# A change to a kernel

A Trainium2 kernel in raw Bass for eight cores. Each change is traced through the code before it is run; then its result is given, and at the end why.

## The inputs

From the reference program:

~~~python
D_MODEL = 2048
BATCH = 4
SEQ = 2048
DEPTH = 1
HEAD_DIM = 64
ATTN_HEADS = D_MODEL // 128
KV_HEADS = ATTN_HEADS // 4
Q_DIM = ATTN_HEADS * HEAD_DIM
KV_DIM = KV_HEADS * HEAD_DIM
WINDOW = 128
ATTN_BLOCK = 128
ROPE_THETA = 10000.0
D_INNER = D_MODEL
SSM_HEAD_DIM = 64
SSM_HEADS = D_INNER // SSM_HEAD_DIM
SSM_GROUPS = 4
D_STATE = 128
CONV_WIDTH = 4
CHUNK = 128
CONV_DIM = D_INNER + 2 * SSM_GROUPS * D_STATE
FFN_HIDDEN = -(-(8 * D_MODEL) // (3 * 256)) * 256
PLE_DIM = 256
IN_DIM = Q_DIM + 2 * KV_DIM + D_INNER + CONV_DIM + SSM_HEADS + 2 * D_MODEL
NORM_EPS = 1e-6
SSM_NORM_EPS = 1e-5
def setup_inputs(seed: int = 0) -> dict:
    key = jax.random.key(seed)
    ks = jax.random.split(key, 24)
    L = DEPTH
    ones_noise = lambda k, shape: 1.0 + 0.05 * jax.random.normal(k, shape, jnp.float32)
    dt0 = jnp.exp(jax.random.uniform(ks[5], (L, SSM_HEADS), jnp.float32, np.log(1e-3), np.log(1e-1)))
    return {
        "x": jax.random.normal(ks[0], (BATCH, SEQ, D_MODEL), jnp.float32),
        "p": jax.random.normal(ks[1], (DEPTH, BATCH, SEQ, PLE_DIM), jnp.float32),
        "positions": jnp.tile(jnp.arange(SEQ, dtype=jnp.int32)[None], (BATCH, 1)),
        "g_mix": ones_noise(ks[2], (L, D_MODEL)),
        "w_in": _dense(ks[3], (L, D_MODEL, IN_DIM), D_MODEL),
        "conv_w": _dense(ks[4], (L, CONV_WIDTH, CONV_DIM), CONV_WIDTH),
        "conv_b": 0.02 * jax.random.normal(ks[6], (L, CONV_DIM), jnp.float32),
        "dt_bias": dt0 + jnp.log(-jnp.expm1(-dt0)),
        "a_log": jnp.log(jax.random.uniform(ks[7], (L, SSM_HEADS), jnp.float32, 1.0, 16.0)),
        "d_skip": ones_noise(ks[8], (L, SSM_HEADS)),
        "g_ssd": ones_noise(ks[9], (L, D_INNER)),
        "sinks": 0.5 * jax.random.normal(ks[10], (L, ATTN_HEADS), jnp.float32),
        "w_attn_br": _dense(ks[11], (L, Q_DIM, D_MODEL), Q_DIM),
        "w_ssd_br": _dense(ks[12], (L, D_INNER, D_MODEL), D_INNER),
        "w_o": _dense(ks[13], (L, D_MODEL, D_MODEL), D_MODEL),
        "g_ffn": ones_noise(ks[14], (L, D_MODEL)),
        "w_gate": _dense(ks[15], (L, D_MODEL, FFN_HIDDEN), D_MODEL),
        "w_up": _dense(ks[16], (L, D_MODEL, FFN_HIDDEN), D_MODEL),
        "w_down": _dense(ks[17], (L, FFN_HIDDEN, D_MODEL), FFN_HIDDEN),
        "g_ple": ones_noise(ks[18], (L, D_MODEL)),
        "w_ple_gate": _dense(ks[19], (L, D_MODEL, D_MODEL), D_MODEL),
        "w_ple_proj": _dense(ks[20], (L, PLE_DIM, D_MODEL), PLE_DIM),
        "g_final": ones_noise(ks[21], (D_MODEL,)),
    }
~~~

## The kernel

This version passes the check below. Parts that the changes do not touch are left out, as marked.

~~~python
import math
import numpy as np
from contextlib import ExitStack
import concourse.bass as bass
import concourse.mybir as mybir
from concourse.bass_utils import run_bass_kernel_spmd
F32 = mybir.dt.float32
BF16 = mybir.dt.bfloat16
I32 = mybir.dt.int32
ALU = mybir.AluOpType
AF = mybir.ActivationFunctionType
AX = mybir.AxisListType
D = 2048
KC = 16
# ... lines 15 to 51 left out
class Banks:
    def __init__(self, banks, full, free):
        self.banks, self.full, self.free = banks, full, free
        self.n = 0
        self.at = {}
        self.given = {k: 0 for k in free}
        self.frees = []
        self.bk = {}
        self.fresh = 0
    def use(self, banks):
        self.banks, self.fresh = banks, self.n
    def claim(self, key, by):
        u = self.n
        self.n += 1
        assert key not in self.at, key
        self.given[by] += 1
        self.at[key] = u
        self.frees.append((by, self.given[by]))
        before = None
        if u - self.fresh >= len(self.banks):
            who, value = self.frees[u - len(self.banks)]
            before = (self.free[who], value)
        self.bk[key] = self.banks[(u - self.fresh) % len(self.banks)]
        return self.bk[key], before
    def bank(self, key):
        return self.bk[key]
    def filled(self, key):
        return self.at[key] + 1
    def freed(self, key):
        return self.frees[self.at[key]][1]
class Count:
    def __init__(self, sem):
        self.sem, self.n = sem, 0
    def up(self, ins):
        ins.then_inc(self.sem, 1)
        self.n += 1
        return self.n
# ... lines 89 to 103 left out
CONV_BLOCKS = [b for g in range(4) for b in (4 * g, 4 * g + 1, 4 * g + 2, 4 * g + 3, 16 + g, 20 + g)]
# ... lines 105 to 116 left out
def build(NT):
    TK = NT * 128
    MW = min(512, TK)
    NG = TK // MW
# ... lines 121 to 143 left out
    with st:
        AW = 53000
        A = Arena(st.enter_context(nc.sbuf_tensor("arena", [128, AW], F32))[:], AW)
        pb = [st.enter_context(nc.psum_tensor("pb%d" % i, [128, 512], F32)) for i in range(8)]
        def sem(name):
            return st.enter_context(nc.semaphore(name))
        cst = A.lo_alloc([128, CST_W], F32)
        def C(name, a=None, b=None):
            o, w = CST[name]
            if a is None:
                return cst[:, o:o + w]
            return cst[:, o + a:o + b]
# ... lines 156 to 163 left out
        UT = A.lo_alloc([128, KC, TK], BF16)
# ... lines 165 to 221 left out
        rstd = A.lo_alloc([128, TK], F32)
# ... lines 223 to 226 left out
        conv_m = conv_buffers()
        HI_C = A.hi
        A.hi = m
        szb = [A.alloc([128, MW], F32) for _ in range(4)]
# ... lines 231 to 278 left out
        s_end = {x: sem("stage_end_" + x) for x in ("pe", "act", "dve", "pool")}
# ... lines 280 to 282 left out
        s_acc_act = sem("acc_free_act")
        s_acc_dve = sem("acc_free_dve")
# ... lines 285 to 303 left out
        s_dve = sem("dve_step")
# ... lines 305 to 313 left out
        s_pt_act = sem("att_probs_t_free")
# ... lines 315 to 321 left out
        s_halo = sem("conv_halo")
        s_conv = sem("conv_done")
        s_silu = sem("conv_silu")
        s_dd = sem("ssd_sums")
        s_ee = sem("ssd_exp")
        s_dd_act = sem("ssd_decay_free")
        s_mb = sem("ssd_tokens")
        s_mb_dve = sem("ssd_tokens_free_dve")
        s_yr = sem("ssd_out")
        s_yr_act = sem("ssd_out_free_act")
        s_yr_dve = sem("ssd_out_free_dve")
        s_tk = sem("ssd_b_copied")
        s_mt = sem("ssd_mt")
# ... lines 335 to 340 stand in the diff
        s_sq = sem("z_square")
        s_mg = sem("merge_done")
        s_h = [sem("h_landed%d" % m) for m in range(KC)]
        s_p = sem("p_landed")
# ... lines 345 to 354 left out
        s_out = sem("out_stored")
        acc = Banks(pb[0:4], s_acc, {"act": s_acc_act, "dve": s_acc_dve})
        aux = Banks(pb[4:7], s_aux, {"act": s_aux_act, "dve": s_aux_dve})
        stb = Banks(pb[7:8], s_st, {"dve": s_st_dve})
# ... lines 359 to 365 stand in the diff
        CH = {}
        LAST = []
        rope_units = {"p": [(b, 0) for b in range(2)],
                      "k": [(b, tg) for b in range(2) for tg in range(NG)],
                      "q": [(hp, tg) for hp in range(8) for tg in range(NG)]}
        ROPE0 = {"p": 0, "k": 2, "q": 2 + 2 * NG}
        conv_p_units = [(blk, tg) for tg in range(NG) for blk in (0, 1)] + [(blk, tg) for blk in CONV_BLOCKS if 2 <= blk < 20 for tg in range(NG)]
        conv_p_blocks = [b for b, tg in conv_p_units if tg == 0]
        conv_m_blocks = CONV_BLOCKS
        conv_m_units = [(blk, tg) for blk in conv_m_blocks for tg in range(NG)]
# ... lines 376 to 391 left out
        CONV0 = {"p": 0, "m": 20}
        zunits = [(fb, tg) for fb in range(12) for tg in range(NG)] + [(fb, tg) for tg in range(NG) for fb in range(12, 16)]
        NX, NZ = len(conv_m_units), len(zunits)
        T0 = 14
        NSQ = 8 * NT
# ... lines 397 to 407 stand in the diff
        DTM = {"raw": 1, "a": 2, "cum": 4, "cs": 5, "sub": 6, "exp": 7, "mul": 8}
        quarter = lambda what, pc: [(what, pc, cb, tg) for cb in range(2) for tg in range(NG)]
        MERGE = ([u for pc in range(4) for what in ("gs", "sb") for u in quarter(what, pc)]
                 + [u for pc in range(4) for what in ("ga", "ab") for u in quarter(what, pc)]
                 + [u for pc in range(4, 8) for what in ("ga", "ab", "gs", "sb") for u in quarter(what, pc)])
        NQUAD = 4 * NT
        assert MERGE[NQUAD + 4][0] == "ab"
# ... lines 415 to 424 left out
        def barrier(e, me, k):
            e.drain().then_inc(s_end[me], 1)
            all_ended(e, k)
        def all_ended(e, k):
            for x in ("pe", "act", "dve", "pool"):
                e.wait_ge(s_end[x], k)
        with nc.Block() as block:
            @block.tensor
            def _(e):
# ... lines 434 to 447 left out
                def proj(key, by, wb, cb, nk, src, tg):
                    bk = claim(acc, key, by)
                    for k in range(nk):
                        ins = e.matmul(out=bk[:, 0:MW], lhsT=wb[:, k, cb * 128:(cb + 1) * 128],
                                       rhs=(src[k][:, tg * MW:(tg + 1) * MW] if src is MG else src[:, k, tg * MW:(tg + 1) * MW]), start=(k == 0), stop=(k == nk - 1))
                    ins.then_inc(s_acc, 1)
# ... lines 454 to 470 left out
                def xbc(tag, n, units, src):
                    blk, tg = units[n]
# ... lines 473 to 523 left out
                def s1_tokens(s):
                    g, c = s // NT, s % NT
                    cs = slice(c * 128, (c + 1) * 128)
                    if c == 0:
                        e.wait_ge(s_silu, 5 * (g + 1))
                    bk = claim(aux, ("s1", s), "dve")[:].bitcast(BF16)
                    for i in range(4):
                        e.transpose(out=bk[:, i * 128:(i + 1) * 128], in_=XBX_p[g % 2][:, i, cs], identity=identb)
                    e.transpose(out=bk[:, 512:640], in_=XBB_p[:, g % 2, cs], identity=identb).then_inc(s_aux, 1)
                def s1_state(s):
                    g, c = s // NT, s % NT
                    bk = claim(stb, ("s1", g), "dve") if c == 0 else stb.bank(("s1", g))
                    e.wait_ge(s_aux_dve, aux.freed(("s1", s)))
                    e.matmul(out=bk[:, 0:512], lhsT=Btok_p[s % NS1], rhs=xw_p[s % NS1], start=(c == 0), stop=(c == NT - 1)).then_inc(s_s1, 1)
                def gate_proj(i):
                    fb, tg = zunits[i]
# ... lines 540 to 546 stand in the diff
                    g, c, q = ssd_at(u)
                    cs = slice(c * 128, (c + 1) * 128)
                    if c == 0:
                        e.wait_ge(s_silu, CONV0["m"] + 6 * (g + 1))
                    bk = claim(mbb, ("tk", u), "dve")
                    bt = bk[:].bitcast(BF16)
                    for i in range(4):
                        e.transpose(out=bt[:, i * 128:(i + 1) * 128], in_=XBX[:, 4 * g + i, cs], identity=identb)
                    e.transpose(out=bt[:, 512:640], in_=XBB[:, g, cs], identity=identb)
                    e.matmul(out=bk[:, 384:512], lhsT=XBB[:, g, cs], rhs=XBB[:, 4 + g, cs], start=True, stop=True).then_inc(s_mb, 1)
# ... lines 557 to 565 left out
                def ssd_state(u):
# ... lines 567 to 569 left out
                    e.wait_ge(s_mb_dve, mbb.freed(("tk", u)))
                    e.matmul(out=bk[:, 0:512], lhsT=Btok[k % 3], rhs=xw[k % 3], start=True, stop=True).then_inc(s_yr, 1)
                def ssd_out(u):
                    g, c, q = ssd_at(u)
                    cs = slice(c * 128, (c + 1) * 128)
                    bk = claim(yrb, ("y", u), "dve")
                    e.wait_ge(s_mt, u + 1)
                    e.wait_ge(s_mb_dve, mbb.freed(("tk", u - q)))
# ... lines 578 to 583 left out
                    ins.then_inc(s_yr, 1)
# ... lines 585 to 596 left out
                for t in range(TICKS):
# ... lines 598 to 622 left out
                    if t == MN_WIDE:
                        e.wait_ge(s_mrd, 1)
                        for tg in range(NG):
                            bk = claim(aux, ("mrs", tg), "act")
                            for ti in range(TPG):
                                i = tg * TPG + ti
                                ins = e.matmul(out=bk[:, ti * 128:(ti + 1) * 128], lhsT=C("ones"), rhs=rsd[:, i, :], start=True, stop=True)
                            ins.then_inc(s_aux, 1)
                    if t - 3 in S1_TICK:
                        s1_state(S1_TICK[t - 3][0] * NT + S1_TICK[t - 3][1])
                    if t in S1_TICK:
# ... lines 634 to 640 stand in the diff
                    if t < NX:
                        xbc("m", t, conv_m_units, UT)
                    elif t < NX + NZ:
                        gate_proj(t - NX)
                    if t == DTM["cum"]:
                        e.wait_ge(s_dt1, 6)
                        bk = claim(yrb, "cum", "act")
                        for ti in range(NT):
                            e.matmul(out=bk[:, ti * 64:ti * 64 + 32], lhsT=C("tri"), rhs=dtv_m[:, 1, ti, :], start=True, stop=True)
                            ins = e.matmul(out=bk[:, ti * 64 + 32:ti * 64 + 64], lhsT=C("ones"), rhs=dtv_m[:, 1, ti, :], start=True, stop=True)
                        ins.then_inc(s_yr, 1)
                    if 0 <= u - 4 < NSQ:
                        ssd_out(u - 4)
                    if 0 <= u - 3 < NSQ and ssd_at(u - 3)[2] == 0 and ssd_at(u - 3)[1] < NT - 1:
                        ssd_state(u - 3)
                    if 0 <= u < NSQ:
                        if u == 0:
                            e.wait_ge(s_dt1, 7)
# ... lines 659 to 665 stand in the diff
                    e.matmul(out=bk[:, 0:512].rearrange("p (h k) -> p h k", h=2), lhsT=identb, rhs=bc(amaskb[min(j, 1)].unsqueeze(1), [128, 2, 256]), start=True, stop=False)
                    for i in range(2):
                        ins = e.matmul(out=bk[:, i * 256:(i + 1) * 256], lhsT=QT[hh * 64:(hh + 1) * 64, 4 * b + 2 * half + i, j * 128:(j + 1) * 128],
                                       rhs=KT[hh * 64:(hh + 1) * 64, b, j * 128:j * 128 + 256], start=False, stop=(i == 1))
                    ins.then_inc(s_sc, 1)
                def probs_by_key(n):
                    bk = claim(ptb, n, "act")[:].bitcast(BF16)
# ... lines 673 to 677 left out
                def att_out(n):
                    j, b, hh = quads[n]
                    bk = claim(pvb, n, "act")
                    e.wait_ge(s_pt_act, ptb.freed(n))
                    for kb in range(2):
# ... lines 683 to 688 stand in the diff
                                              "gs": ("w_in", OFF_GS, KC, UT, "act"), "sb": ("w_ssd_br", 0, KC, XBX, "dve")}[what]
                    if cb == 0 and tg == 0:
# ... lines 691 to 702 stand in the diff
                        probs_by_key(t - 2)
                    if 0 <= t - 3 < NQUAD:
                        att_out(t - 3)
                    if cb == 1 and tg == NG - 1:
                        end_chunk(ci)
                barrier(e, "pe", 3)
                acc.use(pb[0:6])
                aux.use(pb[6:8])
                for pc in range(8):
                    wo, ci = chunk(("wo", pc), "w_o", 0, KC, pc * 256, (pc + 1) * 256)
                    for cb in range(2):
                        for tg in range(NG):
                            proj(("wo", pc * 2 + cb, tg), "dve", wo, cb, KC, MG, tg)
                    end_chunk(ci)
                def hsum(n, tg):
# ... lines 718 to 722 left out
                    e.matmul(out=bk[:, 0:MW], lhsT=C("ones"), rhs=ssum[:, tg, :], start=True, stop=True).then_inc(s_aux, 1)
                for gi, (ch0, gch) in enumerate(FGROUPS):
# ... lines 725 to 737 left out
                    for cp in range(4):
                        wdn, ci = chunk(("down", gi, cp), "w_down", ch0, ch0 + gch, cp * 512, (cp + 1) * 512)
                        e.wait_ge(s_acc_dve, acc.freed(("up", gi, gch // 2 - 1, 1, NG - 1)))
# ... lines 741 to 749 left out
                for i in range(NU + 2):
                    if i < NU:
                        m, tg = hunits_out[i]
                        pc = m // 2
                        if pc not in wpg and pc < 4:
                            wpg[pc], _ = chunk(("pg", pc), "w_ple_gate", 0, KC, pc * 256, (pc + 1) * 256)
                        elif pc not in wpg:
                            e.wait_ge(s_wx[pc - 4], 16)
# ... lines 758 to 809 left out
            def _(e):
                step = Count(s_act)
# ... lines 812 to 828 left out
                def evac(tag, n, bufs):
                    blk, tg = (conv_p_units if tag == "p" else conv_m_units)[n]
# ... lines 831 to 837 left out
                def silu(tag, blk, bufs):
                    b = CONV0[tag] + (conv_p_blocks if tag == "p" else conv_m_blocks).index(blk)
                    if tag == "m":
                        dst = XBX[:, blk, :] if blk < 16 else XBB[:, blk - 16, :]
                    else:
                        dst = XBX_p[blk // 4 % 2][:, blk % 4, :] if blk < 16 else XBB_p[:, blk % 2, :]
                        if blk >= 18:
                            e.wait_ge(s_aux, aux.filled(("s1", (blk - 18) * NT + NT - 1)))
                        elif blk >= 8 and blk < 16:
                            e.wait_ge(s_aux, aux.filled(("s1", (blk // 4 - 2) * NT + NT - 1)))
                    e.wait_ge(s_conv, b + 1)
                    e.activation(out=dst, in_=bufs[1][b % 2], func=AF.Silu, bias=C("convb", blk, blk + 1)).then_inc(s_silu, 1)
# ... lines 850 to 867 left out
                for t in range(TICKS):
# ... lines 869 to 888 left out
                    elif d[0] == "h":
                        key = ("h", d[1])
                        e.wait_ge(s_acc, acc.filled(key))
                        e.activation(out=halo[:, d[1], 0:3], in_=acc.bank(key)[:, 1:4], func=AF.Copy).then_inc(s_acc_act, 1)
# ... lines 893 to 901 left out
                    if t == DT_TICK + 1:
# ... lines 903 to 905 left out
                        e.activation(out=dtv_p[:, 0, :, :], in_=dtv_p[:, 4, :, :], func=AF.Ln, bias=C("one")).then_inc(s_dt2, 1)
# ... lines 907 to 919 left out
                barrier(e, "act", 1)
                def ssd_copies(u):
# ... lines 922 to 924 left out
                    if k >= 3 and ssd_at(u - 6)[1] < NT - 1:
                        e.wait_ge(s_yr, yrb.filled(("st", u - 6)))
# ... lines 927 to 935 left out
                def ssd_exp_in(u):
# ... lines 937 to 942 left out
                    e.wait_ge(s_ee, u + 1)
                    for i in range(4):
                        o = bk[:, i * 128:(i + 1) * 128]
# ... lines 946 to 952 stand in the diff
                        e.wait_ge(s_sq, i - 3)
# ... lines 954 to 960 stand in the diff
                        e.wait_ge(s_zs, i - 1)
                    e.activation(out=sqb[i % 2], in_=szb[i % 4], func=AF.Square).then_inc(s_sq, 1)
                for t in range(XT):
                    u = t - T0
                    if 0 <= u - 1 < NSQ:
# ... lines 966 to 968 left out
                    if 0 <= u - 2 < NSQ:
                        ssd_exp_in(u - 2)
                    if 0 <= u - 6 < NSQ and ssd_at(u - 6)[2] == 0 and ssd_at(u - 6)[1] < NT - 1:
                        g = ssd_at(u - 6)[0]
                        e.wait_ge(s_yr_dve, yrb.freed(("st", u - 6)))
                        e.wait_ge(s_yr, yrb.filled(("y", u - 5)))
                        e.activation(out=Sbf[:, g, :], in_=S32[:, g, :], func=AF.Copy).then_inc(s_sb, 1)
                    if t - 1 in V_TICK:
# ... lines 977 to 989 stand in the diff
                        e.wait_ge(s_dt2, 5)
                        e.activation(out=dtv_m[:, 0, :, :], in_=dtv_m[:, 7, :, :], func=AF.Ln, bias=C("one")).then_inc(s_dt2, 1)
                    if t == DTM["cs"]:
                        e.wait_ge(s_yr, yrb.filled("cum"))
                        cc = yrb.bank("cum")[:, 0:NT * 64].rearrange("p (t c) -> p t c", t=NT)
                        e.activation(out=dtv_m[:, 4, :, :], in_=cc[:, :, 0:32], func=AF.Copy).then_inc(s_dt2, 1)
                        e.activation(out=dtv_m[:, 3, :, :], in_=cc[:, :, 32:64], func=AF.Copy).then_inc(s_yr_act, 1)
                    if t == DTM["exp"]:
# ... lines 998 to 1002 left out
                barrier(e, "act", 2)
                def exps(n):
# ... lines 1005 to 1008 left out
                    for i in range(4):
                        ins = e.activation(out=sc[n % 2][:, i, :], in_=sct.bank((n, i // 2))[:, i % 2 * 256:(i % 2 + 1) * 256], func=AF.Exp, scale=0.125,
                                           bias=a_[:, 1, i:i + 1], accum_out=a_[:, 2, i:i + 1])
# ... lines 1012 to 1014 left out
                def probs_copy(n):
                    e.wait_ge(s_pt, ptb.filled(n))
                    if n >= 2:
                        e.wait_ge(s_pv, n - 1)
                    e.activation(out=PT[n % 2].rearrange("p h b q -> p (h b q)"), in_=ptb.bank(n)[:].bitcast(BF16), func=AF.Copy).then_inc(s_pt_act, 1)
# ... lines 1020 to 1025 left out
                for t, (what, pc, cb, tg) in enumerate(MERGE):
                    if 0 <= t - 3 < NQUAD:
                        probs_copy(t - 3)
                    if 0 <= t - 4 < NQUAD:
                        att_copy(t - 4)
                    if 0 <= t - 1 < NQUAD:
# ... lines 1032 to 1038 stand in the diff
                        continue
                    if (cb, tg) in taken:
                        e.wait_ge(s_acc_dve, acc.freed(taken[(cb, tg)]))
                    e.wait_ge(s_acc, acc.filled(key))
                    e.activation(out=th[cb * NG + tg], in_=acc.bank(key)[:, 0:MW], func=AF.Tanh, scale=0.5).then_inc(s_acc_act, 1)
                barrier(e, "act", 3)
                def square(n, u, ready):
# ... lines 1046 to 1050 left out
                    e.activation(out=sq[i % 2], in_=H[:, m, tg * MW:(tg + 1) * MW], func=AF.Square, scale=D ** -0.5).then_inc(s_hq, 1)
                def root(n, tgs=range(NG)):
                    for tg in tgs:
                        key = ("hs", n, tg)
                        e.wait_ge(s_aux, aux.filled(key))
                        e.activation(out=rsH[:, tg, :], in_=aux.bank(key)[:, 0:MW], func=AF.Sqrt, bias=C("epsn")).then_inc(s_aux_act, 1)
# ... lines 1057 to 1059 left out
                for gi, (ch0, gch) in enumerate(FGROUPS):
                    for pp in range(gch // 2):
                        if gi == 0 and pp == 0:
                            root(0)
                        for cb in range(2):
                            for tg in range(NG):
                                e.wait_ge(s_gn, i + 1)
                                if i >= 2 * NG:
                                    e.wait_ge(s_acc_dve, acc.freed(("up",) + before + (cb, tg)))
                                e.activation(out=sgf[cb][tg], in_=acc.bank(("gate", gi, pp, cb, tg))[:, 0:MW], func=AF.Silu).then_inc(s_acc_act, 1)
# ... lines 1070 to 1077 left out
                for i in range(NU + 3):
                    if i < NU:
                        e.wait_ge(s_gn, GU + i + 1)
                        if i >= 4:
                            e.wait_ge(s_acc_dve, acc.freed(("pp",) + hunits_out[i - 4]))
                        e.activation(out=sgp[i % 4], in_=acc.bank(("pg",) + hunits_out[i])[:, 0:MW], func=AF.Sigmoid).then_inc(s_acc_act, 1)
                    if i >= 3:
# ... lines 1085 to 1088 left out
                        e.activation(out=sq[(i - 3) % 2], in_=H[:, m, tg * MW:(tg + 1) * MW], func=AF.Square, scale=D ** -0.5).then_inc(s_hq, 1)
# ... lines 1090 to 1093 left out
            def _(e):
                step = Count(s_dve)
                def chain(ins):
                    step.up(ins)
                    e.wait_ge(s_dve, step.n)
                def angles(bufs, cosv, sinv):
# ... lines 1100 to 1105 left out
                    for dst, shift in ((sinv, 0.0), (cosv, math.pi / 2.0)):
# ... lines 1107 to 1115 left out
                        chain(e.tensor_scalar(out=kq, in0=dst, scalar1=-math.pi, scalar2=2.0 * math.pi, op0=ALU.is_lt, op1=ALU.mult))
                        chain(e.tensor_tensor(out=dst, in0=dst, in1=kq, op=ALU.add))
                        e.tensor_scalar(out=dst, in0=dst, scalar1=math.pi, scalar2=-math.pi, op0=ALU.min, op1=ALU.max).then_inc(s_ang, 1)
                def rope(tag, u, dst, cosv, sinv):
# ... lines 1120 to 1124 left out
                    e.tensor_tensor(out=r1[:, 0:ncols], in0=acc.bank(key)[:, 0:ncols], in1=cosv, op=ALU.mult).then_inc(s_acc_dve, 1)
                    e.wait_ge(s_aux, aux.filled(rkey))
                    e.tensor_tensor(out=r2[:, 0:ncols], in0=aux.bank(rkey)[:, 0:ncols], in1=sinv, op=ALU.mult).then_inc(s_aux_dve, 1)
# ... lines 1128 to 1139 stand in the diff
                        e.wait_ge(s_halo, b + 1)
                    if b - 2 >= CONV0[tag]:
                        e.wait_ge(s_silu, b - 1)
                    chain(e.tensor_scalar(out=o, in0=p[:, 0:TK], scalar1=cw(0), scalar2=None, op0=ALU.mult))
                    for j in range(1, 4):
                        ins = e.scalar_tensor_tensor(out=o, in0=p[:, j:j + TK], scalar=cw(j), in1=o, op0=ALU.mult, op1=ALU.add)
                        if j < 3:
                            chain(ins)
                        else:
                            ins.then_inc(s_conv, 1)
                e.wait_ge(s_cst, 16)
                for dst, name in ((identb, "ident"), (rotmb, "rotm"), (trib, "tri"), (amaskb[0], "amask0"), (amaskb[1], "amask")):
                    e.tensor_copy(out=dst, in_=C(name)).then_inc(s_cstb, 1)
                e.tensor_scalar(out=nsink, in0=C("sinks"), scalar1=-1.0, scalar2=None, op0=ALU.mult).then_inc(s_cstb, 1)
# ... lines 1154 to 1157 left out
                for q in range(NQ):
                    e.wait_ge(s_aux_act, aux.freed(("ps", q)))
                    e.reciprocal(out=rsq[q % 2], in_=rsq[q % 2]).then_inc(s_rq, 1)
                    e.wait_ge(s_rq, q + 1)
                    for k in range(KC):
                        ins = e.scalar_tensor_tensor(out=UTp[:, k, q * 256:(q + 1) * 256], in0=(xq + xq2)[q][:, k, :], scalar=C("gmix", k, k + 1), in1=rsq[q % 2], op0=ALU.mult, op1=ALU.mult)
# ... lines 1164 to 1171 left out
                for t in range(TICKS):
# ... lines 1173 to 1185 left out
                    if S1_TICK.get(t - 4, (0, 0))[1] == NT - 1:
                        g = S1_TICK[t - 4][0]
                        e.wait_ge(s_s1, NT * (g + 1))
                        e.tensor_scalar(out=S32[:, g, :], in0=stb.bank(("s1", g))[:, 0:512], scalar1=C("flag"), scalar2=None, op0=ALU.mult).then_inc(s_st_dve, 1)
                    if t in MN_MUL:
                        q, half = MN_MUL[t]
                        e.wait_ge(s_aux_act, aux.freed(("mrs", q * 256 // MW)))
                        e.wait_ge(s_mxg, 2 * q + half + 1)
                        ins = e.tensor_tensor(out=UT[:, 8 * half:8 * half + 8, q * 256:(q + 1) * 256], in0=xq[q % 2][:, 8 * half:8 * half + 8, :],
# ... lines 1195 to 1202 left out
                    if t == DT_TICK + 1:
                        key = ("dt", "p")
                        e.wait_ge(s_acc, acc.filled(key))
                        raw = acc.bank(key)[:, 0:NT * 32].rearrange("p (t h) -> p t h", t=NT)
                        e.tensor_tensor(out=dtv_p[:, 4, :, :], in0=raw, in1=bc(C("dtb").unsqueeze(1), [128, NT, 32]), op=ALU.add).then_inc(s_acc_dve, 1)
                        e.wait_ge(s_acc_dve, acc.freed(key))
# ... lines 1209 to 1212 left out
                    if t == DT_TICK + 5:
                        e.wait_ge(s_dt2, 3)
                        e.wait_ge(s_aux_act, aux.freed(("cum", "p")))
# ... lines 1216 to 1221 left out
                    if t == MN_DIAG:
                        e.wait_ge(s_msq, NT + 1)
                        chain(e.reciprocal(out=rsc[:, 2, :], in_=rsc[:, 1, :]))
                        e.tensor_tensor(out=rsd, in0=bc(C("ident").unsqueeze(1), [128, NT, 128]), in1=bc(rsc[:, 2, :].unsqueeze(2), [128, NT, 128]), op=ALU.mult).then_inc(s_mrd, 1)
                rope_unit(open_rope[1], open_rope[2])
                barrier(e, "dve", 1)
                v = lambda i: dtv_m[:, i, :, :]
                def ssd_by_token(u):
# ... lines 1230 to 1233 left out
                    if k >= 3:
                        e.wait_ge(s_yr, yrb.filled(("y", u - 5)))
                    e.tensor_tensor(out=xd[k % 3].rearrange("p (h d) -> p h d", h=8), in0=src, in1=bc(dtv_m[:, 0, c, 8 * g:8 * g + 8].unsqueeze(2), [128, 8, 64]), op=ALU.mult)
                    e.tensor_tensor(out=xw[k % 3].rearrange("p (h d) -> p h d", h=8), in0=src, in1=bc(dtv_m[:, 6, c, 8 * g:8 * g + 8].unsqueeze(2), [128, 8, 64]), op=ALU.mult)
                    e.tensor_tensor(out=cbm[k % 3], in0=mbb.bank(("tk", u))[:, 384:512], in1=C("tri"), op=ALU.mult).then_inc(s_mb_dve, 1)
                def ssd_mt(u):
                    e.wait_ge(s_dd_act, ddb.freed(u))
                    e.wait_ge(s_mb_dve, kth(u) + 1)
                    if u >= 2:
                        e.wait_ge(s_yr, yrb.filled(("y", u - 2)))
                    e.tensor_tensor(out=MT[u % 2], in0=eD[u % 2], in1=bc(cbm[kth(u) % 3].unsqueeze(1), [128, 4, 128]), op=ALU.mult).then_inc(s_mt, 1)
                def ssd_state_add(u):
                    g, c, q = ssd_at(u)
                    e.wait_ge(s_yr, yrb.filled(("st", u)))
                    e.wait_ge(s_sm, (NT - 1) * g + c + 1)
                    e.tensor_tensor(out=S32[:, g, :], in0=S32[:, g, :], in1=yrb.bank(("st", u))[:, 0:512], op=ALU.add).then_inc(s_yr_dve, 1)
                def ssd_y(u):
                    g, c, q = ssd_at(u)
                    cs = slice(c * 128, (c + 1) * 128)
                    bk = yrb.bank(("y", u))
                    e.wait_ge(s_yr, yrb.filled(("y", u)))
                    e.wait_ge(s_ee, u + 1)
                    chain(e.tensor_tensor(out=yt[u % 2], in0=bk[:, 256:512], in1=eE[u % 6], op=ALU.mult))
                    e.tensor_tensor(out=yt[u % 2], in0=bk[:, 0:256], in1=yt[u % 2], op=ALU.add).then_inc(s_yr_dve, 1)
                    e.wait_ge(s_yr_dve, yrb.freed(("y", u)))
                    for j in range(2):
                        b = 4 * g + 2 * q + j
                        ins = e.scalar_tensor_tensor(out=XBX[:, b, cs], in0=XBX[:, b, cs], scalar=C("dcol", b, b + 1), in1=yt[u % 2][:, j * 128:(j + 1) * 128], op0=ALU.mult, op1=ALU.add)
                    ins.then_inc(s_y, 1)
# ... lines 1263 to 1273 stand in the diff
                        e.wait_ge(s_dt1, 10)
                    if 0 <= u - 1 < NSQ and ssd_at(u - 1)[2] == 0:
                        ssd_by_token(u - 1)
                    if 0 <= u - 3 < NSQ:
                        ssd_mt(u - 3)
                    if 0 <= u - 5 < NSQ:
# ... lines 1280 to 1287 stand in the diff
                        key = ("dt", "m")
                        e.wait_ge(s_acc, acc.filled(key))
                        raw = acc.bank(key)[:, 0:NT * 32].rearrange("p (t h) -> p t h", t=NT)
                        e.tensor_tensor(out=v(7), in0=raw, in1=bc(C("dtb").unsqueeze(1), [128, NT, 32]), op=ALU.add).then_inc(s_acc_dve, 1)
                        e.wait_ge(s_acc_dve, acc.freed(key))
                        e.tensor_scalar(out=v(7), in0=v(7), scalar1=80.0, scalar2=None, op0=ALU.min).then_inc(s_dt1, 1)
                    if t == DTM["a"]:
# ... lines 1295 to 1297 left out
                        chain(e.tensor_copy(out=abf, in_=v(1)))
                        e.tensor_tensor(out=alb, in0=v(1), in1=abf, op=ALU.subtract).then_inc(s_dt1, 1)
                    if t == DTM["sub"]:
                        e.wait_ge(s_dt2, 7)
                        e.wait_ge(s_yr_act, yrb.freed("cum"))
# ... lines 1303 to 1309 left out
                barrier(e, "dve", 2)
                def maxima(n):
# ... lines 1312 to 1319 left out
                    e.tensor_tensor(out=a_[:, 3, :], in0=a_[:, 1, :], in1=C("sinks")[:, 8 * b + hh:8 * b + hh + 7:2], op=ALU.add).then_inc(s_amax, 1)
                def probs(n):
# ... lines 1322 to 1325 left out
                    if n >= 2:
                        e.wait_ge(s_pt, ptb.filled(n - 2))
                    e.tensor_tensor(out=Pn[n % 2], in0=sc[n % 2], in1=bc(a_[:, 5, :].unsqueeze(2), [128, 4, 256]), op=ALU.mult).then_inc(s_apn, 1)
                for t, (what, pc, cb, tg) in enumerate(MERGE):
# ... lines 1330 to 1333 left out
                    if t in (1, 2) and t <= NG:
                        rv = rstd[:, (t - 1) * MW:t * MW]
                        e.wait_ge(s_pt_act, ptb.freed(("ssq", t - 1)))
# ... lines 1337 to 1339 left out
                    if what == "sb":
                        e.wait_ge(s_acc_act, acc.freed(("gs", pc, cb, tg)))
                        chain(e.scalar_tensor_tensor(out=th[slot], in0=th[slot], scalar=1.0, in1=rstd[:, ts], op0=ALU.add, op1=ALU.mult))
                        e.wait_ge(s_acc, acc.filled(key))
                        e.tensor_tensor(out=T2f[:, m, ts] if m < 8 else t2[slot % 2], in0=acc.bank(key)[:, 0:MW], in1=th[slot], op=ALU.mult).then_inc(s_acc_dve, 1)
                        if m >= 8:
                            e.wait_ge(s_acc_dve, acc.freed(key))
                            e.tensor_tensor(out=MG[m][:, ts], in0=t2[slot % 2], in1=t1[slot], op=ALU.add).then_inc(s_mg, 1)
                    elif what == "ab":
                        e.wait_ge(s_acc_act, acc.freed(("ga", pc, cb, tg)))
# ... lines 1350 to 1356 left out
                def add_block(key, m, tg, gname):
                    hv = H[:, m, tg * MW:(tg + 1) * MW]
                    e.wait_ge(s_acc, acc.filled(key))
                    if key[0] == "wo":
                        ins = e.scalar_tensor_tensor(out=hv, in0=acc.bank(key)[:, 0:MW], scalar=0.5, in1=hv, op0=ALU.mult, op1=ALU.add)
                    else:
                        ins = e.tensor_tensor(out=hv, in0=acc.bank(key)[:, 0:MW], in1=hv, op=ALU.add)
# ... lines 1364 to 1445 left out
            def _(e):
# ... lines 1447 to 1462 left out
                def zsum(i):
                    fb, tg = zunits[i]
# ... lines 1465 to 1471 left out
                step = Count(s_pool)
                def chain(ins):
                    step.up(ins)
                    e.wait_ge(s_pool, step.n)
# ... lines 1476 to 1480 left out
                for t in range(TICKS):
                    d = PT_DENSE[t]
                    if d[0] == "x":
                        blk = conv_p_units[d[1]][0]
# ... lines 1485 to 1499 left out
                for t in range(XT):
                    u = t - T0
                    if t < NX:
                        blk, tg = conv_m_units[t]
# ... lines 1504 to 1506 left out
                    elif t < NX + NZ:
                        pc = zunits[t - NX][0] // 2
# ... lines 1509 to 1560 left out
def _pack_cst(inp, hf, NT):
# ... lines 1562 to 1600 left out
    cw = np.asarray(inp["conv_w"][0], np.float32)
# ... lines 1602 to 1619 left out
def make_in_maps(inp, NT):
    x = np.asarray(inp["x"], np.float32)
    B, S, _ = x.shape
    TK = NT * 128
# ... lines 1624 to 1647 left out
def kernel(**inputs):
    x = np.asarray(inputs["x"])
    B, S, _ = x.shape
# ... lines 1651 to 1655 left out
    TK = NT * 128
# ... lines 1657 to 1662 left out
~~~

## The check

Each version is built for the chip and then run in the instruction-level simulator with its race detector on. The run must end, and the outputs must be finite and agree with the reference within bounds. A version can fail by a data race, a semaphore race, a deadlock, NaN or inf, wrong values, a read of memory that it has not written, or a refusal by the build. The simulator fills memory that was never written with NaN and refuses most reads of bytes that still belong to an earlier tile.

## Change 1, to the kernel above

~~~diff
--- before.py
+++ after.py
@@ -335,6 +335,7 @@
         s_y = sem("ssd_y")
         s_sm = sem("ssd_sdecay")
         s_sb = sem("ssd_sbf")
+        s_zt = sem("z_tanh")
         s_vg = sem("z_gained")
         s_zs = sem("z_square_sum")
         s_v = sem("z_gated")
@@ -359,7 +360,7 @@
         sct = Banks(pb[4:7], s_sc, {"act": s_sc_act})
         ddb = Banks(pb[3:5], s_dd, {"act": s_dd_act})
         mbb = Banks(pb[5:6], s_mb, {"dve": s_mb_dve})
-        yrb = Banks(pb[6:8], s_yr, {"act": s_yr_act, "dve": s_yr_dve})
+        yrb = Banks([pb[2], pb[6], pb[7]], s_yr, {"act": s_yr_act, "dve": s_yr_dve})
         ptb = Banks(pb[7:8], s_pt, {"act": s_pt_act})
         pvb = Banks(pb[3:4], s_pv, {"act": s_pv_act})
         PLAN = []
@@ -397,11 +398,11 @@
         ssd_at = lambda u: (u // (2 * NT), u % (2 * NT) // 2, u % 2)
         XT = max(NX + NZ, T0 + NSQ + 6) + 4
         kth = lambda u: u // 2
-        z_tick = lambda i: NX + i // 2 * 2 + 1
+        z_tick = lambda i: NX + i
         def z_ready(i):
             fb, tg = zunits[i]
             u = fb // 4 * 2 * NT + 2 * (tg * TPG + TPG - 1) + fb % 4 // 2
-            return max(z_tick(i) + 1 + i % 2, T0 + u + 6), u
+            return max(z_tick(i) + 1, T0 + u + 6), u
         V_TICK = {}
         for i in range(NZ):
             V_TICK[max(z_ready(i)[0], (max(V_TICK) + 1) if V_TICK else 0)] = i
@@ -540,7 +541,7 @@
                     if fb % 2 == 0 and tg == 0:
                         wch[("z", fb // 2)] = chunk(("z", fb // 2), "w_in", 0, KC, OFF_Z + fb * 128, OFF_Z + fb * 128 + 256)
                     w, ci = wch[("z", fb // 2)]
-                    proj(("z", i), "act", w, fb % 2, KC, UT, tg)
+                    proj(("z", i), "dve", w, fb % 2, KC, UT, tg)
                     if fb % 2 == 1 and tg == NG - 1:
                         end_chunk(ci)
                 def ssd_tokens(u):
@@ -634,7 +635,7 @@
                         s1_tokens(S1_TICK[t][0] * NT + S1_TICK[t][1])
                 rot(open_rot[0], open_rot[1], MW)
                 barrier(e, "pe", 1)
-                acc.use(pb[0:3])
+                acc.use(pb[0:2])
                 dtproj("m", UT)
                 for t in range(XT):
                     u = t - T0
@@ -659,7 +660,7 @@
                         if ssd_at(u)[2] == 0:
                             ssd_tokens(u)
                         ssd_decays(u)
-                barrier(e, "pe", 2)
+                e.drain().then_inc(s_end["pe"], 1)
                 def scores(n, half):
                     j, b, hh = quads[n]
                     bk = claim(sct, (n, half), "act")
@@ -683,6 +684,10 @@
                         ins = e.matmul(out=bk[hh * 64:(hh + 1) * 64, 0:512], lhsT=Vt[:, j + kb, (2 * b + hh) * 64:(2 * b + hh + 1) * 64],
                                        rhs=PT[n % 2][:, :, kb, :], start=(kb == 0), stop=(kb == 1))
                     ins.then_inc(s_pv, 1)
+                e.wait_ge(s_acc_dve, acc.freed(("z", NZ - 1)))
+                e.wait_ge(s_dd_act, NSQ)
+                e.wait_ge(s_mb_dve, NSQ // 2)
+                e.wait_ge(s_yr_dve, yrb.freed(("y", NSQ - 1)))
                 acc.use(pb[0:3])
                 for t, (what, pc, cb, tg) in enumerate(MERGE):
                     name, off, nk, src, by = {"ga": ("w_in", OFF_GA, KC, UT, "act"), "ab": ("w_attn_br", 0, 8, attnT, "dve"),
@@ -691,12 +696,15 @@
                         w, ci = chunk((what, pc), name, 0, nk, off + pc * 256, off + (pc + 1) * 256)
                     if t < NQUAD:
                         scores(t, 0)
+                    if what == "sb" and pc == 0 and cb == 0 and tg == 0:
+                        e.wait_ge(s_vg, NZ)
                     if what == "ab" and t == NQUAD + 4:
                         e.wait_ge(s_pv_act, NQUAD)
                     proj((what, pc, cb, tg), by, w, cb, nk, src, tg)
                     if t < NQUAD:
                         scores(t, 1)
                     if t < NG:
+                        e.wait_ge(s_zs, NZ)
                         bk = claim(ptb, ("ssq", t), "act")
                         e.matmul(out=bk[:, 0:MW], lhsT=C("ones"), rhs=rstd[:, t * MW:(t + 1) * MW], start=True, stop=True).then_inc(s_pt, 1)
                     if 0 <= t - 2 < NQUAD:
@@ -946,7 +954,7 @@
                         ins = e.activation(out=o, in_=o, func=AF.Relu, scale=-1.0, bias=dtv_m[:, 2, c, h0 + i:h0 + i + 1])
                     e.wait_ge(s_act, step.up(ins))
                     e.activation(out=eD[u % 2].rearrange("p h l -> p (h l)"), in_=bk[:, 0:512], func=AF.Exp, scale=-1.0).then_inc(s_dd_act, 1)
-                def zsilu(i):
+                def ztanh(i):
                     e.wait_ge(s_acc, acc.filled(("z", i)))
                     if i >= 4:
                         e.wait_ge(s_vg, i - 3)
@@ -954,7 +962,7 @@
                     else:
                         e.wait_ge(s_conv, CONV0["m"] + 24)
                         e.wait_ge(s_silu, CONV0["m"] + 24)
-                    e.activation(out=szb[i % 4], in_=acc.bank(("z", i))[:, 0:MW], func=AF.Silu).then_inc(s_acc_act, 1)
+                    e.activation(out=szb[i % 4], in_=acc.bank(("z", i))[:, 0:MW], func=AF.Tanh, scale=0.5).then_inc(s_zt, 1)
                 def zsquare(i):
                     e.wait_ge(s_v, i + 1)
                     if i >= 2:
@@ -977,13 +985,12 @@
                         zsquare(V_TICK[t - 1])
                     if t < NX:
                         evac("m", t, conv_m)
-                        if conv_m_units[t][1] == 0 and t >= NG:
-                            silu("m", conv_m_units[t - 1][0], conv_m)
-                    elif t == NX:
+                        if conv_m_units[t][1] == 1 and t >= NG:
+                            silu("m", conv_m_units[t - 2][0], conv_m)
+                    if t == NX:
                         silu("m", conv_m_units[NX - 1][0], conv_m)
-                    elif t < NX + NZ and (t - NX) % 2 == 1:
-                        zsilu(t - NX - 1)
-                        zsilu(t - NX)
+                    if NX <= t < NX + NZ:
+                        ztanh(t - NX)
                     if t == DTM["raw"]:
                         e.wait_ge(s_dt1, 5)
                         e.activation(out=dtv_m[:, 7, :, :], in_=dtv_m[:, 7, :, :], func=AF.Exp).then_inc(s_dt2, 1)
@@ -1032,7 +1039,7 @@
                         exps(t - 1)
                     if t < NG:
                         e.wait_ge(s_pt, ptb.filled(("ssq", t)))
-                        e.activation(out=rstd[:, t * MW:(t + 1) * MW], in_=ptb.bank(("ssq", t))[:, 0:MW], func=AF.Sqrt, scale=1.0 / D, bias=C("epss")).then_inc(s_pt_act, 1)
+                        e.activation(out=rstd[:, t * MW:(t + 1) * MW], in_=ptb.bank(("ssq", t))[:, 0:MW], func=AF.Sqrt, scale=0.25 / D, bias=C("epss")).then_inc(s_pt_act, 1)
                     key = (what, pc, cb, tg)
                     if what in ("ab", "sb"):
                         taken[(cb, tg)] = key
@@ -1128,12 +1135,35 @@
                     e.wait_ge(s_acc_dve, acc.freed(key))
                     e.wait_ge(s_aux_dve, aux.freed(rkey))
                     e.tensor_tensor(out=dst, in0=r1[:, 0:ncols], in1=r2[:, 0:ncols], op=ALU.add).then_inc(s_rope, 1)
+                def conv_half(n, p, o):
+                    blk, tg = conv_m_units[n]
+                    b = CONV0["m"] + conv_m_blocks.index(blk)
+                    cw = lambda j: C("convw", blk * 4 + j, blk * 4 + j + 1)
+                    e.wait_ge(s_acc_act, acc.freed(("xbc", "m", n)))
+                    e.wait_ge(s_halo, b + 1)
+                    if b - 2 >= CONV0["m"]:
+                        e.wait_ge(s_silu, b - 1)
+                    chain(e.tensor_scalar(out=o, in0=p[:, 0:TK], scalar1=cw(0), scalar2=None, op0=ALU.mult))
+                    step.up(e.scalar_tensor_tensor(out=o, in0=p[:, 1:1 + TK], scalar=cw(1), in1=o, op0=ALU.mult, op1=ALU.add))
+                def conv_rest(n):
+                    blk, tg = conv_m_units[n]
+                    if tg < NG - 1:
+                        return
+                    b = CONV0["m"] + conv_m_blocks.index(blk)
+                    p, o = conv_m[0][b % 2], conv_m[1][b % 2]
+                    cw = lambda j: C("convw", blk * 4 + j, blk * 4 + j + 1)
+                    e.wait_ge(s_dve, step.n)
+                    chain(e.scalar_tensor_tensor(out=o, in0=p[:, 2:2 + TK], scalar=cw(2), in1=o, op0=ALU.mult, op1=ALU.add))
+                    e.scalar_tensor_tensor(out=o, in0=p[:, 3:3 + TK], scalar=cw(3), in1=o, op0=ALU.mult, op1=ALU.add).then_inc(s_conv, 1)
                 def conv(tag, n, bufs):
                     blk, tg = (conv_p_units if tag == "p" else conv_m_units)[n]
                     if tg < NG - 1:
                         return
                     b = CONV0[tag] + (conv_p_blocks if tag == "p" else conv_m_blocks).index(blk)
                     p, o = bufs[0][b % 2], bufs[1][b % 2]
+                    if tag == "m":
+                        conv_half(n, p, o)
+                        return
                     cw = lambda j: C("convw", blk * 4 + j, blk * 4 + j + 1)
                     e.wait_ge(s_acc_act, acc.freed(("xbc", tag, n)))
                     if tag == "m":
@@ -1263,11 +1293,14 @@
                 def zgate(i):
                     fb, tg = zunits[i]
                     yv = XBX[:, fb, tg * MW:(tg + 1) * MW]
-                    e.wait_ge(s_acc_act, acc.freed(("z", i)))
+                    e.wait_ge(s_acc_dve, acc.freed(("z", i)))
                     e.wait_ge(s_y, z_ready(i)[1] + 1)
                     e.tensor_tensor(out=szb[i % 4], in0=yv, in1=szb[i % 4], op=ALU.mult).then_inc(s_v, 1)
                     e.wait_ge(s_v, i + 1)
-                    e.tensor_scalar(out=yv, in0=szb[i % 4], scalar1=C("gssd", fb, fb + 1), scalar2=None, op0=ALU.mult).then_inc(s_vg, 1)
+                    e.tensor_scalar(out=yv, in0=szb[i % 4], scalar1=C("gssd", fb, fb + 1), scalar2=0.5, op0=ALU.mult, op1=ALU.mult).then_inc(s_vg, 1)
+                def zsilu2(i):
+                    e.wait_ge(s_zt, i + 1)
+                    e.scalar_tensor_tensor(out=szb[i % 4], in0=szb[i % 4], scalar=1.0, in1=acc.bank(("z", i))[:, 0:MW], op0=ALU.add, op1=ALU.mult).then_inc(s_acc_dve, 1)
                 for t in range(XT):
                     u = t - T0
                     if u == 1:
@@ -1280,8 +1313,12 @@
                         if ssd_at(u - 5)[2] == 0 and ssd_at(u - 5)[1] < NT - 1:
                             ssd_state_add(u - 5)
                         ssd_y(u - 5)
+                    if 0 <= t - 1 - NX < NZ:
+                        zsilu2(t - 1 - NX)
                     if t in V_TICK:
                         zgate(V_TICK[t])
+                    if 1 <= t <= NX:
+                        conv_rest(t - 1)
                     if t < NX:
                         conv("m", t, conv_m)
                     if t == DTM["raw"]:
~~~

### Trace

1. The hunks in order.
   - Semaphore `s_zt` is added.
   - `yrb` goes from pb[6:8] to pb2, pb6 and pb7.
   - `z_tick` becomes `NX + i`, so `z_ready` and `V_TICK` move.
   - z projections are freed by "dve" instead of "act".
   - `acc.use(pb[0:3])` becomes `acc.use(pb[0:2])` for the second stage.
   - PE's barrier 2 becomes a drain plus increment. Four waits are added before the merge loop, then waits on `s_vg` and `s_zs` inside it.
   - `zsilu` becomes `ztanh`, with Tanh of z/2 written into `szb`.
   - The ACT loop shifts silu to the tg == 1 ticks and runs one `ztanh` per tick.
   - The Sqrt scale becomes 0.25/D.
   - DVE's "m" convolution splits into `conv_half` and `conv_rest`.
   - `zgate` waits on `s_acc_dve` and multiplies by 0.5. `zsilu2` is new.
   - The DVE loop calls `zsilu2` and `conv_rest`.

2. Sizes. Eight cores share 4 × 2048 tokens. If each core holds 1024 of them, NT = 8, TK = 1024, MW = 512, NG = 2 and TPG = 4. The lines that set NT are left out. The new `conv_m_units[t][1] == 1` paired with `units[t - 2]` fits NG = 2. Then NX = 48, NZ = 32, NSQ = 64 and XT = max(80, 84) + 4 = 88.

3. Arithmetic. Is silu rebuilt correctly? `ztanh` gives tanh(z/2), and `zsilu2` gives (tanh + 1)·z = 2·silu(z). The gated value is therefore doubled and its squares are four times larger, which 0.25/D undoes. The factor 0.5 in the `yv` store undoes the doubling there. The values agree.

4. `yrb` on three banks. pb2 belonged to `acc` in the first stage, and PE's barrier 1 lies between. In the second stage `acc` holds only pb0 and pb1, so pb2 has a single owner. A claim with index at least 3 waits for the claim three earlier, which used the same bank. This is consistent.

5. `acc` on two banks, first trips. The PE order is `acc.use(pb[0:2])`, `dtproj("m", UT)`, then the loop with `xbc("m", t, ...)`. `use` sets `fresh = n`. DVE reads `acc.bank(("dt", "m"))` and increments `s_acc_dve` for it, so the dt projection is an `acc` claim freed by "dve".
   - Offset 0: ("dt","m") takes pb0 with no wait.
   - Offset 1: ("xbc","m",0) takes pb1 with no wait.
   - Offset 2: ("xbc","m",1) takes pb0. Here `u - self.fresh >= len(self.banks)` is 2 >= 2, so `before` is the dt claim's free, and PE waits on `s_acc_dve` for it.

   With three banks, offset 2 went to pb2 without a wait, and the dt free was first needed by ("xbc","m",2).

6. Does DVE free the dt claim before it needs unit 1? The DVE loop prints, in order, `ssd_y`, `zsilu2`, `zgate`, `conv_rest(t - 1)`, `conv("m", t, conv_m)`, then `if t == DTM["raw"]:`, with `"raw": 1`.
   - t = 0: `conv` of unit 0 has tg = 0 < NG − 1 and returns. The raw branch is not taken.
   - t = 1: `conv_rest(0)` returns for the same reason. `conv("m", 1)` has tg = 1 and enters `conv_half`, whose first instruction is `e.wait_ge(s_acc_act, acc.freed(("xbc", "m", 1)))`. Only after that does the raw branch read the dt bank and perform `.then_inc(s_acc_dve, 1)`.

7. Who raises `s_acc_act` to that value? ACT's `evac("m", 1, ...)` does, at its tick 1, after PE has filled ("xbc","m",1). Part of its body is left out, but `acc.freed` of that key counts ACT's free of that very claim. ACT has no earlier spare increment that could reach it, since `given["act"]` rises by one per claim freed by ACT and unit 1 is the latest such claim. PE's matmuls for unit 1 stand behind the wait of step 5.

   The cycle is: DVE waits for ACT's evacuation of unit 1; ACT waits for PE's fill of unit 1; PE waits for DVE's dt free; and that increment sits later on DVE's own queue. The Trainium skill's PSUM page calls the VectorE queue strict FIFO, so the dt addition cannot overtake the blocked wait.

8. Could another line give the dt free earlier? Neither the `u == 1` branch nor any ssd call runs at t = 0 or 1, because T0 = 14 makes u negative. The `s_acc_dve` target is the dt claim's own ordinal, and the other "dve" claims ahead of it are first-stage ones. `zsilu2` starts only at t = 49. The cycle stays closed with NG = 2.

   With NG = 1, unit 0 has tg = 0 = NG − 1 and the dt wait would fall on unit 1 in the same way. With a larger NG the first convolution falls at a later tick, but `== 1` in the silu schedule would then name units whose convolution is not complete.

9. The convolution split. `conv_rest` waits `s_dve` at the current `step.n`, which covers the second accumulation. Block b's rest runs at tick 2b + 2 and its silu at ACT tick 2b + 3. The last rest is at t = 48 and the last silu at `t == NX`. No order is missing here.

10. z schedule. `ztanh(i)` at tick 48 + i needs `zgate(i-4)`. V_TICK is 49 + i through i = 23, then 74 to 77, and 82 to 85 for the last four. `ztanh(28)` at tick 76 needs `zgate(24)` at 74, and `ztanh(31)` at tick 79 needs `zgate(27)` at 77. PE's unit i waits for `zsilu2(i-2)` at DVE tick 47 + i, one tick behind. This part closes.

11. PE without barrier 2. Banks 0 and 1 are covered by the last z free, 3 and 4 by `s_dd_act` at 64, 5 by `s_mb_dve` at 32, and 2, 6 and 7 by the last y free. `rstd` is guarded by `s_zs` at 32, and `XBX` by `s_vg` at 32 before the first "sb". The printed accesses are ordered. Weight buffers behind `chunk` are left out.

12. Weighing. The later-stage edits close on the printed lines. The reduction of `acc` to two banks makes unit 1 depend on the dt free, while DVE waits for unit 1 before issuing that free. This is fixed by queue order on every schedule and strikes at tick 1 of the second stage, ahead of everything else changed. The forecast is a deadlock.

Verdict before the run: it deadlocks (chance of passing: 4 in 100).

### Result

The version deadlocked.

~~~text
DeadlockException: Deadlock detected!
simulate(): machine quiescent with 5 timeline(s) still parked — deadlock:
  Core 0: PE waits for DVE, DVE waits for ACT, ACT waits for PE.
  Core 0: PE is stuck at I-2126 (EventSemaphore, just before kernel.py:452): acc_free_dve (Sem117) is 23 and must be >= 24. DVE I-17522 (TensorTensor, kernel.py:1328) would add 1, but comes 6 instructions after I-17516, where DVE is stuck; 440 more instructions would add to it.
  Core 0: DVE is stuck at I-17516 (EventSemaphore, just before kernel.py:1146): acc_free_act (Sem116) is 54 and must be >= 55. ACT I-14205 (Activation, kernel.py:845) would add 1, but comes 1 instruction after I-14204, where ACT is stuck; 230 more instructions would add to it.
  Core 0: ACT is stuck at I-14204 (EventSemaphore, just before kernel.py:845): acc_full (Sem115) is 78 and must be >= 79. PE I-2142 (Matmult, kernel.py:452) would add 1, but comes 16 instructions after I-2126, where PE is stuck; 670 more instructions would add to it.
  Core 0: PL is stuck at I-21420 (EventSemaphore, just before kernel.py:1491): acc_full (Sem115) is 78 and must be >= 81. PE I-2142 (Matmult, kernel.py:452) would add 1, but comes 16 instructions after I-2126, where PE is stuck; 670 more instructions would add to it.
  Core 0: SP is stuck at I-13689 (EventSemaphore, just after kernel.py:809): stage_end_pe (Sem103) is 1 and must be >= 3. PE I-5057 (Drain, just after kernel.py:584) would add 1, but comes 2931 instructions after I-2126, where PE is stuck; 1 more instruction would add to it.
~~~

## Trying a fix

Steps 5 to 7 found it. PE at I-2126 lacks acc_free_dve 24; DVE I-17522 would give it, six instructions after I-17516, which waits for acc_free_act 55. ACT waits for acc_full 79. The dt addition must precede unit 1's convolution; its two-bank `acc` can then stay.

~~~diff
--- before.py
+++ after.py
@@ -1318,8 +1318,4 @@
                     if t in V_TICK:
                         zgate(V_TICK[t])
-                    if 1 <= t <= NX:
-                        conv_rest(t - 1)
-                    if t < NX:
-                        conv("m", t, conv_m)
                     if t == DTM["raw"]:
                         key = ("dt", "m")
@@ -1329,4 +1325,8 @@
                         e.wait_ge(s_acc_dve, acc.freed(key))
                         e.tensor_scalar(out=v(7), in0=v(7), scalar1=80.0, scalar2=None, op0=ALU.min).then_inc(s_dt1, 1)
+                    if 1 <= t <= NX:
+                        conv_rest(t - 1)
+                    if t < NX:
+                        conv("m", t, conv_m)
                     if t == DTM["a"]:
                         e.wait_ge(s_dt2, 6)
~~~

The dt addition needs only the dt projection, which PE issues before unit 0, so DVE frees pb0 before it waits for unit 1 and the cycle opens. No semaphore total changes, and `step.n` is unaffected because the raw branch makes no chained step. The risk is a second fault in what never ran: the z schedule, or the merge stage without PE's barrier. The printed waits cover both, so a pass is likely. Chance of passing: 84 in 100.

The patched version passed the check.

The run confirms the cause and the forecast, on the simulator only and not on a chip. The patch cures the fault. It adds no wait and keeps two-bank `acc`, the split convolution and the z schedule. It gives up only the old queue order at `DTM["raw"]`: at t = 1 the dt addition precedes the convolution calls, and at other ticks the DVE order is unchanged. The later-stage edits passed together, and none was tested alone.

## Why change 1 failed

The deciding rule comes from the code and the message: a wait must not precede, on one in-order queue, an increment it depends on. With three banks, as in the passing kernel, unit 1 took pb2, and only unit 2 needed the dt free. The Trainium skill's PSUM page makes the VectorE queue strict FIFO and its hang page lists unsatisfiable waits, so a chip would hang too (not run).

The trace in hindsight. The forecast of a deadlock was right, and steps 5 to 7 decided it.

One step is false. Step 8 says that with a larger NG "`== 1` in the silu schedule would then name units whose convolution is not complete". For NG = 4, t = 5 names `conv_m_units[3]`, the last unit of block 0, whose `conv_rest(3)` runs at t = 4; in general t - 2 is the preceding block's last unit.

Step 2 assumed NT = 8, because the lines that set it are left out. Step 9's "No order is missing here" rests partly on the left-out part of `evac`, and step 11 leaves the weight buffers behind `chunk` open. The fix's "The printed waits cover both" rests on the same left-out lines. The patched version passes with those later-stage edits, so the simulator found no fault in them.

To carry over. When a rotating set of PSUM banks is made smaller, recompute which claim each early claim waits for, and check that the engine giving that free does not first wait, on its own in-order queue, for work behind the new claim.
